# A change to a kernel

A Trainium2 kernel in Tile. Each change is traced through the code before it is run; then its result is given, and at the end why.

## The inputs

From the reference program:

~~~python
D_MODEL = 1024
BATCH = 1
SEQ = 512
DEPTH = 2
PLE_DIM = 256
N_MIXERS = 4
GROUP_W = 256
MIX_W = N_MIXERS * GROUP_W
EPS = 1e-6
CONV_K = 4
RET_HEADS = 4
RET_HD = GROUP_W // RET_HEADS
RET_CHUNK = 128
ROPE_BASE = 10000.0
LRU_BLOCKS = 4
LRU_BW = GROUP_W // LRU_BLOCKS
LRU_C = 8.0
S5_GW = 16
S5_GROUPS = GROUP_W // S5_GW
S5_STATE = 64
GDN_HEADS = 4
GDN_HD = GROUP_W // GDN_HEADS
GDN_CHUNK = 64
PEER_HEADS = 8
PEER_NKEYS = 128
PEER_N = PEER_NKEYS * PEER_NKEYS
PEER_DKEY = 128
PEER_HALF = PEER_DKEY // 2
PEER_TOPK = 16
PEER_BLOCK = 128
IN_SIZES = (GROUP_W, GROUP_W, GROUP_W, GROUP_W,
            GROUP_W, GROUP_W,
            GROUP_W,
            3 * GROUP_W, GDN_HEADS, GDN_HEADS, GROUP_W)
IN_W = sum(IN_SIZES)
IN_SPLITS = [int(c) for c in np.cumsum(IN_SIZES)[:-1]]
kernel_name = 'hybrid_retention_rglru_s5_gdn_peer'
~~~

The reference program's inputs, by name, type and shape:

~~~text
x: float32 [1, 512, 1024]
p: float32 [2, 1, 512, 256]
positions: int32 [1, 512]
mix_norm: float32 [2, 1024]
w_in: float32 [2, 1024, 2824]
ret_gn: float32 [2, 256]
lru_conv_w: float32 [2, 4, 256]
lru_conv_b: float32 [2, 256]
lru_w_a: float32 [2, 4, 64, 64]
lru_b_a: float32 [2, 256]
lru_w_x: float32 [2, 4, 64, 64]
lru_b_x: float32 [2, 256]
lru_lambda: float32 [2, 256]
s5_a_re: float32 [2, 16, 64]
s5_a_im: float32 [2, 16, 64]
s5_b_re: float32 [2, 16, 64, 16]
s5_b_im: float32 [2, 16, 64, 16]
s5_c_re: float32 [2, 16, 16, 64]
s5_c_im: float32 [2, 16, 16, 64]
s5_d: float32 [2, 256]
s5_log_dt: float32 [2, 16]
s5_glu_w: float32 [2, 256, 512]
s5_glu_b: float32 [2, 512]
gdn_conv_w: float32 [2, 4, 768]
gdn_a_log: float32 [2, 4]
gdn_dt_bias: float32 [2, 4]
gdn_norm: float32 [2, 64]
branch_norm: float32 [2, 4, 256]
w_out: float32 [2, 1024, 1024]
ffn_norm: float32 [2, 1024]
peer_wq: float32 [2, 1024, 1024]
peer_subkeys: float32 [2, 8, 2, 128, 64]
peer_u: float32 [2, 16384, 1024]
peer_v: float32 [2, 16384, 1024]
ple_norm: float32 [2, 1024]
ple_wg: float32 [2, 1024, 1024]
ple_wp: float32 [2, 256, 1024]
final_norm: float32 [1024]
~~~

## The kernel

This version passes the check below. Parts that the changes do not touch are left out, as marked.

~~~python
import math
from contextlib import ExitStack
import numpy as np
import concourse.bass as bass
import concourse.tile as tile
from concourse import mybir
from concourse._compat import with_exitstack
F32 = mybir.dt.float32
F32R = mybir.dt.float32r
I32 = mybir.dt.int32
U32 = mybir.dt.uint32
BF16 = mybir.dt.bfloat16
F16 = mybir.dt.float16
AF = mybir.ActivationFunctionType
ALU = mybir.AluOpType
AX = mybir.AxisListType
PSUM = bass.MemoryType.PSUM
DRAM = bass.MemoryType.DRAM
P = 128
T = 512
NTB = 4
D = 1024
KD = 8
L = 2
EPS = 1e-6
TWO_PI = 2.0 * math.pi
# ... lines 27 to 29 left out
    def __init__(self):
        self.off = {}
        self.parts = []
        self.n = 0
    def add(self, name, a):
        a = np.asarray(a, dtype=np.float32)
        assert a.shape[0] == P, (name, a.shape)
        self.off[name] = (self.n, a.shape[1:])
        flat = a.reshape(P, -1)
        self.parts.append(flat)
        self.n += flat.shape[1]
    def pack(self):
        return np.ascontiguousarray(np.concatenate(self.parts, axis=1))
def view(tl, fields, name):
    o, shp = fields[name]
    n = int(np.prod(shp)) if shp else 1
    ap = tl[:, o : o + n]
    if len(shp) == 2:
        ap = ap.rearrange("p (a b) -> p a b", a=shp[0])
    elif len(shp) == 3:
        ap = ap.rearrange("p (a b c) -> p a b c", a=shp[0], b=shp[1])
    elif len(shp) == 4:
        ap = ap.rearrange("p (a b c d) -> p a b c d", a=shp[0], b=shp[1], c=shp[2])
    return ap
# ... lines 54 to 64 left out
    lv = []
# ... lines 66 to 78 left out
LAMBDA_CD = [float((1.0 - 2.0 ** (-5.0 - h)) ** 128) for h in range(4)]
def col(v, n):
    return np.asarray(v).reshape(n, P).T
def rep(v):
    v = np.asarray(v).reshape(-1)
    return np.broadcast_to(v, (P, v.size))
def gain_vec(inp):
    f = Fields()
    for l in range(L):
        for k, n in (("mixg", "mix_norm"), ("ffng", "ffn_norm"), ("pleg", "ple_norm"), ("bng", "branch_norm")):
            f.add(k + str(l), col(np.asarray(inp[n])[l], 8))
    return f
# ... lines 91 to 111 left out
    def l2(a):
        a = np.broadcast_to(a[:, None, :], (16, 16, 64)) if a.ndim == 2 else a.transpose(0, 2, 1)
        return a.reshape(2, 8, 16, 64).transpose(1, 2, 0, 3).reshape(P, 128)
# ... lines 115 to 123 left out
def host_arrays(inp):
    A = {}
# ... lines 126 to 157 left out
    A = {k: np.ascontiguousarray(v) for k, v in A.items()}
    lay = {"a": ca.off, "b": cb.off, "g": gf.off, "l": lf[0].off, "s": sf[0].off}
    return A, lay
def drain(*gens):
    live = [[g, w] for g, w in gens]
    while live:
        for e in list(live):
            for _ in range(e[1]):
                try:
                    next(e[0])
                except StopIteration:
                    live.remove(e)
                    break
def banks(pp, tag, bufs):
    return lambda: pp.tile([P, T], F32, name="ps_" + tag, tag=tag, bufs=bufs)
class Z:
    def at(self, kd):
        return self.hi[:, kd, :], self.lo[:, kd, :]
class Mixed:
    def __init__(self, pool):
        self.pool, self.s, self.f = pool, {}, {}
    def tile(self, kc, part, dt):
        n = "zm%d%d" % (kc, part)
        return self.pool.tile([P, 2, T], dt, name=n, tag=n)
    def spare(self, kc, part):
        if (kc, part) not in self.s:
            self.s[kc, part] = self.tile(kc, part, F32)
        return self.s[kc, part]
    def at(self, kd):
        kc = kd // 2 * 2
        if kc not in self.f:
            self.f[kc] = [self.tile(kc, i, F32R) for i in range(2)]
        return [t[:, kd - kc, :] for t in self.f[kc]]
def ncols(f):
    return sum(int(np.prod(s)) for _, s in f.values())
class Ker:
    def __init__(self, ctx, tc, ap, lay):
# ... lines 195 to 197 left out
        self.V, self.A, self.G, self.PE = nc.vector, nc.scalar, nc.gpsimd, nc.tensor
        self.main = ctx.enter_context(tc.tile_pool(name="main", bufs=1))
        m = self.main
        self.ca = m.tile([P, ncols(lay["a"])], F32, name="ca")
        self.gv = m.tile([P, ncols(lay["g"])], F32, name="gv")
        self.pos = m.tile([P, NTB], I32, name="pos")
# ... lines 204 to 206 left out
    def load_consts(self):
        nc = self.nc
        nc.sync.dma_start(self.ca, self.ap["consts_a"])
        nc.sync.dma_start(self.gv, self.ap["gains"])
        nc.sync.dma_start(self.pos, self.ap["posT"])
        self.ident = self.c("ident")
    def c(self, n):
        if n in self.lay["a"]:
            return view(self.ca, self.lay["a"], n)
        return view(self.cb, self.lay["b"], n)
    def gain(self, n, l):
        return view(self.gv, self.lay["g"], n + str(l))
    def pool(self, c, n, side=None, **k):
        self.uid += 1
        k.setdefault("bufs", 1)
        if k.get("space") != DRAM:
            k["reuse_waits"] = "tile"
            if side:
                k["side"] = side
        return c.enter_context(self.tc.tile_pool(name="%s%d" % (n, self.uid), **k))
    def open_h(self, src, side):
        self.hctx = ExitStack()
        p = self.pool(self.hctx, "hp", side)
        self.h = p.tile([P, NTB, D], F32, name="h")
        for cs in (slice(0, 512), slice(512, 1024)):
            for tb in range(NTB):
                self.nc.sync.dma_start(self.h[:, tb, cs], src[tb * P : (tb + 1) * P, cs])
    def close_h(self):
        self.hctx.close()
        self.h = None
    def open_z(self, side):
# ... lines 238 to 240 left out
        z.hi = p.tile([P, KD, T], F32R, name="zhi")
        z.lo = p.tile([P, KD, T], F32R, name="zlo")
        z.rb = p.tile([P, T], F32, name="zrb")
        z.ss = p.tile([P, NTB, 4], F32, name="zss")
        z.s1 = p.tile([P, NTB], F32, name="zs1")
        z.rs = p.tile([P, NTB], F32, name="zrs")
        z.rsh = p.tile([P, NTB], F32, name="zrsh")
        z.pool, z.ctx = p, c
        return z
    def load_mix(self, pool, l):
        self.cb = pool.tile([P, ncols(self.lay["b"])], F32, name="cb")
        self.vec = pool.tile([P, ncols(self.lay["l"])], F32, name="vec")
        self.nc.sync.dma_start(self.vec, self.ap["lvec"][l])
        self.nc.sync.dma_start(self.cb, self.ap["consts_b"])
    def vv(self, n):
        return view(self.vec, self.lay["l"], n)
    def rsqrt(self, pool, out, x, n, tag):
        V = self.V
        y = out
        t = pool.tile([P, n], F32, name="rsq_t", tag=tag + "t")
        V.tensor_scalar(y.bitcast(I32), x.bitcast(I32), -0.5, 1597463007.0, op0=ALU.mult, op1=ALU.add)
        for _ in range(3):
            V.tensor_tensor(t, y, y, op=ALU.mult)
            V.scalar_tensor_tensor(t, t, -0.5, x, op0=ALU.mult, op1=ALU.mult)
            V.scalar_tensor_tensor(y, t, 1.5, y, op0=ALU.add, op1=ALU.mult)
    def reduce(self, x, g):
        self.V.tensor_reduce(g, x, axis=AX.X, op=ALU.add)
    def tt(self, out, a, b, op, eng=None):
        (eng or self.V).tensor_tensor(out, a, b, op=op)
    def mul(self, out, a, b, eng=None):
        (eng or self.V).tensor_tensor(out, a, b, op=ALU.mult)
    def add(self, out, a, b, eng=None):
        (eng or self.V).tensor_tensor(out, a, b, op=ALU.add)
    def sub(self, out, a, b, eng=None):
        (eng or self.V).tensor_tensor(out, a, b, op=ALU.subtract)
    def stt(self, out, a, s, b, op0, op1):
        self.V.scalar_tensor_tensor(out, a, s, b, op0=op0, op1=op1)
    def act(self, out, x, f, **k):
        self.A.activation(out, x, f, **k)
    def mm(self, out, l, r, start=True, stop=True):
        self.PE.matmul(out, l, r, start=start, stop=stop)
    def split(self, hi, lo, x, lo_eng=None):
        self.A.copy(hi, x)
        (lo_eng or self.V).tensor_tensor(lo, x, hi.bitcast(F32), op=ALU.subtract)
    def group3(self, out, lh, ll, rh, rl, first, last):
        self.mm(out, lh, rh, first, False)
        self.mm(out, lh, rl, False, False)
        self.mm(out, ll, rh, False, last)
    def z_cols(self, z, gain, i, bank, pool, squares=True):
        for kd in (2 * i, 2 * i + 1):
            ps = bank()
            for tb in range(NTB):
                self.PE.transpose(ps[:, tb * P : (tb + 1) * P], self.h[:, tb, kd * P : (kd + 1) * P], self.ident)
            self.act(z.hi[:, kd, :], ps, AF.Copy, scale=gain[:, kd : kd + 1])
            self.stt(z.lo[:, kd, :], ps, gain[:, kd : kd + 1], z.hi[:, kd, :].bitcast(F32), ALU.mult, ALU.subtract)
        if squares:
            for tb in range(NTB):
                sq = pool.tile([P, 256], F32, name="zsq", tag="zsq", bufs=1)
                self.act(sq, self.h[:, tb, 256 * i : 256 * i + 256], AF.Square, accum_out=z.ss[:, tb, i : i + 1])
    def z_all(self, z, gain, bank, pool):
        for i in range(4):
            self.z_cols(z, gain, i, bank, pool, False)
        for tb in range(NTB):
            sq = pool.tile([P, D], F32, name="zsqa", tag="zsqa")
            self.act(sq, self.h[:, tb, :], AF.Square, accum_out=z.s1[:, tb : tb + 1])
        self.z_scale(z, bank, pool, False)
    def z_scale(self, z, bank, pool, parts=True):
        V = self.V
# ... lines 309 to 313 left out
        ps = bank()
        for tb in range(NTB):
            b = pool.tile([P, P], F32, name="zbc", tag="zbc", bufs=2)
            V.tensor_copy(b, z.rs[:, tb : tb + 1].to_broadcast([P, P]))
            self.mm(ps[:, tb * P : (tb + 1) * P], b, self.ident)
        self.act(z.rb, ps, AF.Copy)
    WR = 2
    def proj(self, z, wap, blocks, pool, bank, wmax=256, lo_eng=None, per=2):
        nc = self.nc
        raws, sp = {}, {}
        NB = len(blocks)
        def load(x):
            i, hf = divmod(x, 2)
            if i >= NB:
                return
            c0, n = blocks[i][:2]
            r = pool.tile([P, 4, wmax], F32, name="wraw", tag="wraw", bufs=self.WR)
            nc.sync.dma_start(r[:, :, :n], wap[512 * hf : 512 * hf + 512, c0 : c0 + n].rearrange("(k p) c -> p k c", p=P))
            raws[x] = r
        def spl(x):
            if x // 2 >= NB:
                return
            n = blocks[x // 2][1]
            hi = pool.tile([P, 4, wmax], F32R, name="whi", tag="whi", bufs=3)
            lo = pool.tile([P, 4, wmax], F32R, name="wlo", tag="wlo", bufs=3)
            self.split(hi[:, :, :n], lo[:, :, :n], raws.pop(x)[:, :, :n], lo_eng)
            sp[x] = (hi, lo)
            load(x + self.WR)
# ... lines 342 to 347 left out
        for i, (c0, n, kind, cons) in enumerate(blocks):
            nj = n // P if kind == "C" else NTB
            for j in range(nj):
                ps = bank()
                for kd in range(KD):
# ... lines 353 to 356 left out
                    if kind == "C":
                        cs = slice(j * P, (j + 1) * P)
                        self.group3(ps, hi[:, cs], lo[:, cs], zh, zl, f, e)
                    else:
                        zs = slice(j * P, (j + 1) * P)
                        self.group3(ps[:, :n], zh[:, zs], zl[:, zs], hi[:, :n], lo[:, :n], f, e)
                    if kd == 3 and j == nj - 1:
                        spl(2 * i + 3)
                    if e:
                        cons(j, ps)
                        if j == 0:
                            spl(2 * i + 2)
                    if (kd + 1) % (per if kind == "C" else 2 * per) == 0:
                        yield
    def softplus(self, pool, out, x, n, tag):
        V = self.V
        e = pool.tile([P, n], F32, name="sp_e", tag=tag + "e")
        z = pool.tile([P, n], F32, name="sp_z", tag=tag + "z")
        z2 = pool.tile([P, n], F32, name="sp_z2", tag=tag + "z2")
        q = pool.tile([P, n], F32, name="sp_q", tag=tag + "q")
        self.stt(e, x, -1.0, x, ALU.mult, ALU.max)
        self.act(e, e, AF.Exp, scale=-1.0)
        V.tensor_scalar(z, e, 2.0, None, op0=ALU.add)
        V.reciprocal(z, z)
# ... lines 381 to 388 left out
    def conv(self, out, ps, w, b=None):
        if b is None:
            self.V.tensor_scalar(out, ps, w[:, 3:4], None, op0=ALU.mult)
        else:
            self.V.tensor_scalar(out, ps, w[:, 3:4], b, op0=ALU.mult, op1=ALU.add)
        for s in (1, 2, 3):
            self.stt(out[:, s:], ps[:, : T - s], w[:, 3 - s : 4 - s], out[:, s:], ALU.mult, ALU.add)
    def d_alloc(self, pool, cpool):
        self.dc = cpool.tile([P, 6, T], F32, name="dc")
        self.dba = pool.tile([P, NTB, 8], F32, name="dba")
        self.sdg = pool.tile([P, NTB, 256], F32, name="sdg")
    def scaled(self, ps):
        x = self.cvpool.tile([P, T], F32, name="cvx", tag="cvx", bufs=1)
        self.mul(x, ps, self.z.rb)
        return x
    def d_cons_qkv(self, b0):
        def f(j, ps):
            b = b0 + j
            y = self.dc[:, b, :]
            self.conv(y, self.scaled(ps), self.vv("gdn_cw")[:, b, :])
            self.act(y, y, AF.Silu)
        return f
    def d_cons_g(self, tb, ps):
        rs = self.z.rs[:, tb : tb + 1]
        self.V.tensor_scalar(self.dba[:, tb, :], ps[:, 0:8], rs, None, op0=ALU.mult)
        self.act(self.sdg[:, tb, :], ps[:, 8:264], AF.Silu, scale=rs)
    def gen_D(self, pool, sp, bank):
        c = self.c
        V, G, A = self.V, self.G, self.A
        H = 4
        t16 = lambda n: pool.tile([P, NTB, H], F32, name=n)
        f16 = lambda t: t.rearrange("p a b -> p (a b)")
        bc = lambda t, n: t.unsqueeze(2).to_broadcast([P, t.shape[1], n])
        r4 = lambda t: t.rearrange("p (a b) -> p a b", a=4)
        fl = lambda t: t.rearrange("p a b -> p (a b)")
        beta, la, eg, es = t16("dbeta"), t16("dla"), t16("deg"), t16("des")
        xx = t16("dxx")
        ea = pool.tile([P, H], F32, name="dea")
        self.act(beta, self.dba[:, :, 0:4], AF.Tanh, scale=0.5)
        V.tensor_scalar(beta, beta, 0.5, 0.5, op0=ALU.mult, op1=ALU.add)
        self.act(ea, self.vv("gdn_alog"), AF.Exp)
        self.add(xx, self.dba[:, :, 4:8], self.vv("gdn_dtb").unsqueeze(1).to_broadcast([P, NTB, H]))
        self.softplus(pool, f16(la), f16(xx), 16, "dsp")
        self.stt(la, la, -1.0, ea.unsqueeze(1).to_broadcast([P, NTB, H]), ALU.mult, ALU.mult)
        yield
        ps = bank()
        self.mm(ps[:, 0:16], c("tri"), f16(la))
        self.mm(ps[:, 16:32], c("mEE")[:, 0], f16(la))
        for i in range(8):
            lab = pool.tile([P, 2, 64], F32, name="dlab", tag="dlab", bufs=2)
            G.tensor_copy(lab, f16(la)[:, 2 * i : 2 * i + 2].unsqueeze(2).to_broadcast([P, 2, 64]))
            self.mm(ps[:, 32 + 2 * i : 34 + 2 * i], fl(lab), c("blkind"))
        cdb = pool.tile([P, NTB, 2, 2], F32, name="dcdb")
        self.act(f16(eg), ps[:, 0:16], AF.Exp)
        self.act(f16(es), ps[:, 16:32], AF.Exp)
        self.act(cdb.rearrange("p a b c -> p (a b c)"), ps[:, 32:48], AF.Exp)
        yield
        S = pool.tile([P, 2, P], F32, name="dS")
# ... lines 447 to 449 left out
        ss, rs = pool.tile([P, NTB, 8], F32, name="dss"), pool.tile([P, NTB, 8], F32, name="drs")
        sc = pool.tile([P, 6, NTB, H], F32, name="dsc")
        qks, vbs = [], []
        for tb in range(NTB):
            ts = slice(tb * P, (tb + 1) * P)
            qk = sp.tile([P, 8, 64], F32, name="dqk", tag="dqk", bufs=4)
            vb = pool.tile([P, 256], F32, name="dvb", tag="dvb", bufs=4)
            ps = bank()
            for b in range(4):
                self.PE.transpose(ps[:, b * P : (b + 1) * P], self.dc[:, b, ts], self.ident)
            self.act(fl(qk), ps, AF.Copy)
            sq = sp.tile([P, 8, 64], F32, name="dsq", tag="dnk", bufs=2)
            G.tensor_tensor(sq, qk, qk, op=ALU.mult)
# ... lines 463 to 465 left out
            for b in range(2):
                self.PE.transpose(ps2[:, b * P : (b + 1) * P], self.dc[:, 4 + b, ts], self.ident)
            self.mul(r4(vb), r4(ps2[:, 0:256]), bc(beta[:, tb, :], 64))
            qks.append(qk)
# ... lines 470 to 481 left out
        def prep(tb):
            qk, vb = qks[tb], vbs[tb]
            t4 = lambda n, s: pool.tile([P] + s, F32, name=n, tag=n, bufs=4)
            kT = t4("dkT", [4, 2, P])
            kbg, kde = t4("dkbg", [256]), t4("dkde", [256])
            for hf in range(2):
                nk = sp.tile([P, 2, 256], F32, name="dnk", tag="dnk", bufs=2)
# ... lines 489 to 492 left out
                for i in range(2):
                    for b in range(2):
                        self.PE.transpose(ps[:, (2 * i + b) * P : (2 * i + b + 1) * P], nk[:, i, b * P : (b + 1) * P], self.ident)
                self.act(kT[:, 2 * hf : 2 * hf + 2].rearrange("p a b c -> p (a b c)"), ps, AF.Copy)
                yield
            self.mul(r4(kbg), qk[:, 4:8, :], bc(sc[:, 2, tb], 64), G)
# ... lines 499 to 501 left out
        def inverse(tb, hp):
            kT, kbg, kde, vb = tk[tb]
            fl2 = lambda t: t.rearrange("p a b c -> p (a b c)")
            la2 = la[:, tb, 2 * hp : 2 * hp + 2].unsqueeze(2).to_broadcast([P, 2, P])
            m2 = lambda a: a.unsqueeze(1).to_broadcast([P, 2, P])
            m4 = lambda n: c(n).unsqueeze(2).to_broadcast([P, 2, 2, P])
            quad = lambda n, b=4: pool.tile([P, 2, 2, P], F32, name=n, tag=n, bufs=b)
            pr = [slice(0, 64), slice(64, 128)]
            lam = quad("dX")
            self.mul(lam[:, 0], m2(c("mEE")[:, 0]), la2, G)
            self.mul(lam[:, 1], m2(c("tri")), la2, G)
            E = quad("dE")
            aT = pool.tile([P, 2, P], F32, name="daT", tag="daT", bufs=8)
            ps = bank()
            self.mm(ps[:, 0:256], c("tri"), fl(lam[:, 0]))
            self.mm(ps[:, 256:512], c("mEE")[:, 0], fl(lam[:, 1]))
            self.act(fl2(E), ps, AF.Exp)
            yield
            self.mul(aT, E[:, 1], m2(c("tri")), G)
            self.mul(E, E, m4("mEE"), G)
            for h in range(2):
                ps = bank()
                kn, kb, qn = kT[pr[h], 0, hp], kT[pr[h], 1, hp], kT[pr[h], 2, hp]
                self.mm(ps[:, 0:128], kb, kn)
                self.mm(ps[:, 128:256], kn, kb)
                self.mm(ps[:, 256:384], kn, qn)
                self.mul(E[:, :, h], ps[:, 0:256].rearrange("p (a b) -> p a b", a=2), E[:, :, h])
                self.mul(aT[:, h], ps[:, 256:384], aT[:, h])
            yield
            X = quad("dX")
            self.mul(X, E, m4("nlv"))
            self.add(X, X, self.ident.unsqueeze(1).unsqueeze(1).to_broadcast([P, 2, 2, P]), G)
            Tm, Mm, Lm = X[:, 0], X[:, 1], E[:, 0]
            yield
            for lv in range(5):
                ps = bank()
                for h in range(2):
                    self.mm(ps[:, h * P : (h + 1) * P], Lm[:, h, :], Mm[:, h, :])
                AT = pool.tile([P, 2, P], F32, name="dAT", tag="dAT", bufs=4)
                self.mul(AT, ps[:, 0:256].rearrange("p (a b) -> p a b", a=2), m2(c("lvT")[:, lv]))
                yield
                ps = bank()
                for h in range(2):
                    if lv < 4:
                        self.mm(ps[:, h * P : (h + 1) * P], AT[:, h, :], Tm[:, h, :])
                    self.mm(ps[:, 256 + h * P : 256 + (h + 1) * P], Tm[:, h, :], AT[:, h, :])
                if lv < 4:
                    self.sub(fl2(X), fl2(X), ps)
                else:
                    self.sub(fl(Mm), fl(Mm), ps[:, 256:512])
                yield
            U = pool.tile([P, P], F32, name="dU", tag="dU", bufs=6)
            wT = pool.tile([P, P], F32, name="dwT", tag="dwT", bufs=6)
            ps = bank()
            for h in range(2):
                hs = slice(128 * hp + 64 * h, 128 * hp + 64 * h + 64)
                self.mm(ps[:, 64 * h : 64 * h + 64], Mm[:, h, :], vb[:, hs])
                self.mm(ps[pr[h], 128:256], kbg[:, hs], Mm[:, h, :])
            self.act(U, ps[:, 0:128], AF.Copy)
            self.act(wT, ps[:, 128:256], AF.Copy)
            res[tb, hp] = (U, wT, aT)
            yield
        def state(tb, hp):
            kT, kbg, kde, vb = tk[tb]
            U, wT, aT = res[tb, hp]
            pr = [slice(0, 64), slice(64, 128)]
            hc = slice(128 * hp, 128 * hp + 128)
            vn = pool.tile([P, P], F32, name="dvn", tag="dvn", bufs=2)
            G.memset(vn[64:128, :], 0.0)
            for c2 in range(2):
                rw = pr[c2]
                ps = bank()
                self.mm(ps[rw, 0:128], wT[:, rw], S[:, hp, :])
                self.sub(vn[rw, :], U[rw, :], ps[rw, 0:128])
                yield
                ps = bank()
# ... lines 578 to 580 left out
                for h in range(2):
                    self.mm(ps2[rw, pr[h]], aT[:, h, rw], vn[:, pr[h]], False, h == 1)
                for h in range(2):
                    self.stt(S[pr[h], hp, pr[h]], S[pr[h], hp, pr[h]], cdb[pr[h], tb, hp, c2 : c2 + 1], ps[pr[h], pr[h]], ALU.mult, ALU.add)
                self.act(self.oD[rw, tb, hc], ps2[rw, 0:128], AF.Copy)
                yield
        def both(*gs):
            live = list(gs)
            while live:
                for g in list(live):
                    try:
                        next(g)
                    except StopIteration:
                        live.remove(g)
                        continue
                    yield
        def st(tb):
            yield from both(state(tb, 0), state(tb, 1))
        def seq(*gs):
            for g in gs:
                yield from g
# ... lines 602 to 604 left out
        def tail(t0, n):
# ... lines 606 to 608 left out
            sq = fl(pool.tile([P, 2, P], F32, name="dsqo", tag="dAT", bufs=4)).unsqueeze(1)
            sm = lambda k, w: pool.tile([P, w], F32, name=k, tag=k + str(n), bufs=2)
# ... lines 611 to 615 left out
            yield
            self.mul(o16, o16, r16.unsqueeze(2).to_broadcast([P, m, 64]))
            self.mul(o, o, sg)
            for t in range(n):
# ... lines 620 to 623 left out
            for t in range(n):
                self.act(o[:, t], o[:, t], AF.Copy, scale=r1[:, t : t + 1])
            yield
            for j in range(2):
                ps = bank()
                for t in range(n):
                    self.PE.transpose(ps[:, t * P : (t + 1) * P], o[:, t, j * P : (j + 1) * P], self.ident)
                g = self.gain("bng", self.l)[:, 6 + j : 7 + j]
                cs = slice(t0 * P, (t0 + n) * P)
                zh, zl = self.zm.at(6 + j)
                self.act(zh[:, cs], ps[:, : n * P], AF.Copy, scale=g)
                self.stt(zl[:, cs], ps[:, : n * P], g, zh[:, cs].bitcast(F32), ALU.mult, ALU.subtract)
                yield
        sg = self.sdg.rearrange("p t (h e) -> p (t h) e", e=64)
        self.mul(sg, sg, self.vv("gdn_norm").unsqueeze(1).to_broadcast([P, 16, 64]), G)
        yield from both(inverse(2, 0), inverse(2, 1), inverse(3, 0), inverse(3, 1), seq(st(0), st(1)))
        yield from both(st(2), tail(0, 1))
        yield from both(st(3), seq(tail(1, 1), tail(2, 1)))
        yield from tail(3, 1)
    def sincos(self, pool, sn, cs, ang, n, tag):
        V = self.V
        k = pool.tile([P, n], F32, name="scK", tag=tag)
        V.tensor_scalar(k, ang, 1.0 / TWO_PI, 12582912.0, op0=ALU.mult, op1=ALU.add)
        V.tensor_scalar(k, k, 12582912.0, None, op0=ALU.subtract)
        self.stt(cs, k, -CW1, ang, ALU.mult, ALU.add)
        self.stt(cs, k, -CW2, cs, ALU.mult, ALU.add)
        V.tensor_scalar(cs, cs, 3.1415925, -3.1415925, op0=ALU.min, op1=ALU.max)
        self.act(sn, cs, AF.Sin)
        self.stt(cs, cs, -1.0, cs, ALU.mult, ALU.min)
        V.tensor_scalar(cs, cs, 0.5 * math.pi, None, op0=ALU.add)
        self.act(cs, cs, AF.Sin)
    def rope_tables(self, dst, pool):
        self.rsin = dst.tile([P, NTB, 32], F32, name="rsin")
        self.rcos = dst.tile([P, NTB, 32], F32, name="rcos")
        fl = lambda t: t.rearrange("p a b -> p (a b)")
        pf = pool.tile([P, NTB], F32, name="posf")
        ang = pool.tile([P, NTB, 32], F32, name="ropea")
        self.V.tensor_copy(pf, self.pos)
        for tb in range(NTB):
            self.V.tensor_scalar(ang[:, tb, :], self.c("invf"), pf[:, tb : tb + 1], None, op0=ALU.mult)
        self.sincos(pool, fl(self.rsin), fl(self.rcos), fl(ang), 128, "ropek")
    def a_alloc(self, pool):
        self.aq = pool.tile([P, NTB, 256], F32, name="aq")
        self.ak = pool.tile([P, NTB, 256], F32, name="ak")
        self.av = pool.tile([P, NTB, 256], F32, name="av")
        self.ag = pool.tile([P, NTB, 256], F32, name="ag")
    def a_cons(self, what):
        def f(tb, ps):
# ... lines 672 to 675 left out
            dst = {"q": self.aq, "k": self.ak, "v": self.av}[what][:, tb, :]
            self.act(dst, ps[:, :256], AF.Copy, scale=rs)
            if what == "v":
                return
            V, G = self.V, self.G
            x = dst.rearrange("p (a b c) -> p a b c", a=4, b=2)
            t1, t2 = x[:, :, 0, :], x[:, :, 1, :]
            cs = self.rcos[:, tb].unsqueeze(1).to_broadcast([P, 4, 32])
            sn = self.rsin[:, tb].unsqueeze(1).to_broadcast([P, 4, 32])
            m = [self.cvpool.tile([P, 4, 32], F32, name="am%d" % i, tag="am%d" % i, bufs=1) for i in range(4)]
            self.mul(m[0], t1, cs)
            self.mul(m[1], t2, sn, G)
            self.mul(m[2], t1, sn)
            self.mul(m[3], t2, cs, G)
            self.sub(t1, m[0], m[1])
            self.add(t2, m[2], m[3], G)
        return f
    def gen_A(self, pool, bank, out):
        V, G, c = self.V, self.G, self.c
        r4 = lambda t: t.rearrange("p (a b) -> p a b", a=4)
        fl = lambda t: t.rearrange("p a b -> p (a b)")
        pr = [slice(0, 64), slice(64, 128)]
        S = pool.tile([P, 2, P], F32, name="aS")
        V.memset(S, 0.0)
        for tb in range(NTB):
            kd = pool.tile([P, 256], F32, name="akd", tag="akd", bufs=2)
            self.mul(r4(kd), r4(self.ak[:, tb]), c("kdec").unsqueeze(2).to_broadcast([P, 4, 64]), G)
            ps = bank()
            for b in range(4):
                self.PE.transpose(ps[:, b * P : (b + 1) * P], (self.aq, self.ak)[b // 2][:, tb, (b % 2) * P : (b % 2 + 1) * P], self.ident)
            qkT = self.zm.spare(0, 0)[:, tb % 2, :].rearrange("p (a b) -> p a b", a=4)
            self.act(fl(qkT), ps, AF.Copy)
            yield
            sT = self.zm.spare(0, 1)[:, tb % 2, :].rearrange("p (a b) -> p a b", a=4)
# ... lines 710 to 720 left out
            for h in range(4):
                self.mm(po[:, 64 * h : 64 * h + 64], sT[:, h, :], self.av[:, tb, 64 * h : 64 * h + 64])
            self.mul(r4(out[:, tb]), r4(ps[:, 0:256]), c("qdec").unsqueeze(2).to_broadcast([P, 4, 64]))
            self.add(out[:, tb], out[:, tb], po[:, 0:256])
            if tb < NTB - 1:
# ... lines 726 to 730 left out
        mu = pool.tile([P, 16], F32, name="amu")
        va = pool.tile([P, 16], F32, name="ava")
        rs = pool.tile([P, 16], F32, name="ars")
        sq = self.zm.spare(0, 1).rearrange("p a (b c) -> p (a b) c", c=64)
        b16 = lambda t: t.unsqueeze(2).to_broadcast([P, 16, 64])
        self.reduce(o16, mu)
        V.tensor_scalar(mu, mu, 1.0 / 64, None, op0=ALU.mult)
        self.sub(o16, o16, b16(mu))
        self.act(sq, o16, AF.Square)
        self.reduce(sq, va)
        V.tensor_scalar(va, va, 1.0 / 64, EPS, op0=ALU.mult, op1=ALU.add)
        self.rsqrt(pool, rs, va, 16, "a16")
        self.mul(o16, o16, b16(rs))
        self.mul(self.ag, self.ag, self.vv("retgn").unsqueeze(1).to_broadcast([P, NTB, 256]), G)
        yield
        self.mul(out, out, self.ag, G)
        yield
    def b_alloc(self, pool):
        self.xb = pool.tile([P, 2, T], F32, name="xb")
        self.lg = pool.tile([P, 2, T], F32, name="lg")
    def b_cons_x(self, j, ps):
        self.conv(self.xb[:, j, :], self.scaled(ps), self.vv("lru_cw")[:, j, :], self.vv("lru_cb")[:, j : j + 1])
    def b_cons_g(self, j, ps):
        self.mul(self.lg[:, j, :], ps, self.z.rb)
    def gen_B(self, l, pool, bank, y):
        V, G = self.V, self.G
        w = pool.tile([P, 2, 2, P], F32, name="lruw")
        self.nc.sync.dma_start(w, self.ap["lru_w"][l])
        t2 = lambda n: pool.tile([P, 2], F32, name=n)
# ... lines 760 to 768 left out
        one = lambda n: pool.tile([P, T], F32, name=n, tag=n)
        for j in range(2):
# ... lines 771 to 777 left out
            self.act(it, ps, AF.Tanh, scale=0.5, bias=bx[:, j : j + 1])
            self.act(a[:, j], rt, AF.Exp, scale=nc8[:, j : j + 1], bias=nc8[:, j : j + 1])
            self.act(th[:, j], rt, AF.Tanh, scale=c8[:, j : j + 1], bias=c8[:, j : j + 1])
            yield
# ... lines 782 to 794 left out
    def finish_B(self, pool, bank, y):
        V = self.V
        sq = self.zm.spare(2, 1)
        self.act(sq, y, AF.Square)
        ones = pool.tile([P, P], F32, name="bones")
        V.memset(ones, 1.0)
        ps = bank()
# ... lines 802 to 804 left out
        ss = pool.tile([P, NTB], F32, name="bss")
        rs = pool.tile([P, NTB], F32, name="brs")
# ... lines 807 to 809 left out
        ps = bank()
        for tb in range(NTB):
            rb = pool.tile([P, P], F32, name="brb", tag="brb", bufs=2)
            V.tensor_scalar(rb, ones, rs[:, tb : tb + 1], None, op0=ALU.mult)
            self.mm(ps[:, tb * P : (tb + 1) * P], rb, self.ident)
        yield
        for j in range(2):
# ... lines 817 to 822 left out
    def finish_T(self, pool, bank, o, kc, tag):
        V = self.V
        ss = pool.tile([P, NTB], F32, name="fss" + tag)
        rs = pool.tile([P, NTB], F32, name="frs" + tag)
        sq = pool.tile([P, 256], F32, name="fsq", tag="fsq")
# ... lines 828 to 843 left out
    def c_alloc(self, pool):
        self.su = pool.tile([P, 2, T], F32, name="su")
    def c_cons(self, j, ps):
        self.mul(self.su[:, j, :], ps, self.z.rb)
    TOFF = [int(v) for v in np.cumsum([0, 2048, 2560, 1024, 2048, 8])]
    def c_views(self, p):
        self.W2 = p[0].rearrange("p (k b r g n) -> p k b r g n", k=4, b=2, r=2, g=2)
        self.CA = p[1].rearrange("p (r q j c) -> p r q j c", r=2, q=8, j=5)
        self.Kb = p[2].rearrange("p (b j c) -> p b j c", b=2, j=4)
        self.E4 = p[3].rearrange("p (r q m) -> p r q m", r=2, q=8)
        self.r4 = p[4]
    def c_load(self, pool, Td):
        p = []
        for i in range(5):
            t = pool.tile([P, self.TOFF[i + 1] - self.TOFF[i]], F32, name="s5t%d" % i, tag="s5t%d" % i)
            self.nc.sync.dma_start(t, Td[:, self.TOFF[i] : self.TOFF[i + 1]])
            p.append(t)
        self.c_views(p)
    def cmul(self, orr, oi, ar, ai, br, bi, t1, t2, eng=None, conj=False):
        self.mul(t1, ar, br)
        self.mul(t2, ai, bi)
        (self.add if conj else self.sub)(orr, t1, t2)
        self.mul(t1, ar, bi, eng)
        self.mul(t2, ai, br, eng)
        (self.sub if conj else self.add)(oi, t1, t2, eng)
    def gen_Cprep(self, l, pool, bank, Td):
        V, G, nc = self.V, self.G, self.nc
        nv = ncols(self.lay["s"])
        raw = pool.tile([P, max(nv, 1024)], F32, name="s5raw", tag="s5raw")
        nc.sync.dma_start(raw, self.ap["s5vec"][l])
        fv = lambda n: view(raw, self.lay["s"], n)
        par = pool.tile([P, 2], F32, name="s5par")
        o = self.lay["b"]["par"][0]
        nc.sync.dma_start(par, self.ap["consts_b"][:, o : o + 2])
        vec = pool.tile([P, 2], F32, name="s5dv")
        o = self.lay["l"]["s5d"][0]
        nc.sync.dma_start(vec, self.ap["lvec"][l][:, o : o + 2])
        N = 136
        t = lambda n, s=[N]: pool.tile([P] + s, F32, name=n)
        p = [pool.tile([P, self.TOFF[i + 1] - self.TOFF[i]], F32, name="s5p%d" % i, tag="s5p%d" % i) for i in range(2)]
# ... lines 884 to 960 left out
        p.append(pool.tile([P, max(nv, 1024)], F32, name="s5p2", tag="s5raw")[:, 0:1024])
# ... lines 962 to 983 left out
        p.append(pool.tile([P, 2048], F32, name="s5p3", tag="s5p0"))
# ... lines 985 to 1000 left out
    def gen_C(self, l, pool, bank, out):
        V, G, nc = self.V, self.G, self.nc
        gw = pool.tile([P, 2, 512], F32, name="gluw")
        nc.sync.dma_start(gw, self.ap["glu_w"][l].rearrange("(k p) c -> p k c", p=P))
        D0 = pool.tile([P, 8, P], F32, name="sD0", tag="sD0")
# ... lines 1006 to 1008 left out
        X = [sp8(4, 0), sp8(4, 1)]
        s1, s2 = (pool.tile([P, 2, T], F32, name=n) for n in ("sx1", "sx2"))
        v8 = lambda t: t.rearrange("p a (b c) -> p (a b) c", b=4)
        xms = v8(s1).rearrange("p (a b) c -> p a b c", a=2)
        fl = lambda t: t.rearrange("p a b -> p (a b)")
# ... lines 1014 to 1030 left out
        Z = pool.tile([P, 2, 8, P], F32, name="sZ", tag="s5t0")
# ... lines 1032 to 1060 left out
        zbs = pool.tile([P, 2, T], F32, name="szb", tag="sD0")
# ... lines 1062 to 1072 left out
    PS, PG = 2000, 2000
    GS = 32768.0
    NA = 52
    CLEN = [16, 8, 5, 4, 3, 2, 2, 2] + [1] * 8
    def u_mm(self, z, bank, hi, lo, out, per=KD):
        ps = bank()
        for kd in range(KD):
            self.group3(ps, hi[:, kd, :], lo[:, kd, :], z.hi[:, kd, :], z.lo[:, kd, :], kd == 0, kd == KD - 1)
            if (kd + 1) % per == 0 and kd < KD - 1:
                yield
        self.mul(out, ps, z.rb)
        self.act(out, out, AF.Gelu_apprx_tanh)
    def gen_ahead(self, l, z, pool, bank, Ad):
        nc = self.nc
        raws, sp = {}, {}
        def load(a):
            if a < self.NA:
                raws[a] = pool.tile([P, KD, P], F32, name="uraw", tag="uraw", bufs=2)
                nc.sync.dma_start(raws[a], self.ap["uT"][l, a])
        def spl(a):
            if a < self.NA:
                hi = pool.tile([P, KD, P], F32R, name="uhi", tag="uhi", bufs=2)
                lo = pool.tile([P, KD, P], F32R, name="ulo", tag="ulo", bufs=2)
                self.split(hi, lo, raws.pop(a), self.G)
                sp[a] = (hi, lo)
# ... lines 1098 to 1101 left out
        for a in range(self.NA):
            load(a + 2)
            spl(a + 1)
            o = pool.tile([P, T], F32, name="aout", tag="aout", bufs=2)
# ... lines 1106 to 1108 left out
    def top16(self, pool, val, idx, src, n):
        V = self.V
        tmp = pool.tile([P, P], F32, name="tk_tmp", tag="tk_tmp", bufs=2)
        V.max(val(0), src)
        V.max_index(idx(0), val(0), src)
        V.match_replace(tmp[:, :n], val(0), src, -3.0e38)
        V.max(val(1), tmp[:, :n])
        V.max_index(idx(1), val(1), tmp[:, :n])
    def topk_tables(self, pool):
        G = self.G
        starts = np.cumsum([0] + self.CLEN)
        self.t_start = pool.tile([P, 16, P], BF16, name="t_start")
        self.t_len = pool.tile([P, 16, P], BF16, name="t_len")
        self.t_row = pool.tile([P, 16, P], BF16, name="t_row")
        for a in range(16):
            G.memset(self.t_start[:, a], float(starts[a]))
            G.memset(self.t_len[:, a], float(self.CLEN[a - 1]) if a else 0.0)
            G.memset(self.t_row[:, a], float(a))
        self.t_iota = pool.tile([P, P, 8], BF16, name="t_iota")
        self.V.tensor_copy(self.t_iota, self.c("iota").unsqueeze(2).to_broadcast([P, P, 8]))
    def gen_select(self, pool, rpool, bank_s, qT, subT, tb, res):
        V, G = self.V, self.G
        H = 8
        starts = np.cumsum([0] + self.CLEN)
        ts = slice(tb * P, (tb + 1) * P)
        t2 = lambda n, s, d=F32, b=1: pool.tile([P] + s, d, name=n, tag=n, bufs=b)
        fl = lambda t: t.rearrange("p a b -> p (a b)")
# ... lines 1136 to 1183 left out
        def tree(x, out, eng):
            n = 16
            while n > 2:
                n //= 2
                eng.tensor_tensor(x[:, 0:n], x[:, 0 : 2 * n : 2], x[:, 1 : 2 * n : 2], op=ALU.add)
            eng.tensor_tensor(out, x[:, 0], x[:, 1], op=ALU.add)
        M = t2("tM", [16, P], BF16)
        W = t2("tW", [16, P], BF16)
# ... lines 1192 to 1205 left out
        ps = bank_s()
        for i in range(3):
            self.PE.transpose(ps[:, i * P : (i + 1) * P], fl(sel[:, i]), self.ident)
        ii = rpool.tile([P, 2, P], BF16, name="tii", tag="tii", bufs=2)
        gh, gl = (rpool.tile([P, P], F16, name=n, tag=n, bufs=2) for n in ("tgh", "tgl"))
# ... lines 1211 to 1215 left out
    def gen_gates(self, pool, bank_g, tb, res, Gd):
        V, G, nc = self.V, self.G, self.nc
        NB = 8
        ii, gh, gl = res[tb]
        def onehots(t0):
            t3 = lambda n: pool.tile([P, P, NB], F16, name=n, tag=n, bufs=2)
            o1, o2, oh, ol = t3("to1"), t3("to2"), t3("toh"), t3("tol")
            over = lambda x: x[:, t0 : t0 + NB].unsqueeze(1).to_broadcast([P, P, NB])
            self.tt(o1, self.t_iota, over(ii[:, 0]), ALU.is_equal)
            self.mul(oh, o1, over(gh), G)
            self.tt(o2, self.t_iota, over(ii[:, 1]), ALU.is_equal)
            self.mul(ol, o1, over(gl))
            return o2, oh, ol
        nxt = onehots(0)
        yield
        for t0 in range(0, P, NB):
# ... lines 1232 to 1234 left out
            if t0 % 32 == 0:
                stg = pool.tile([P, P, 32], F32, name="tstg", tag="tstg", bufs=2)
# ... lines 1237 to 1247 left out
    def peer(self, l, z, sides, prep=None):
        nc = self.nc
        so, sn = sides
        with ExitStack() as c0:
            dr = self.pool(c0, "pdr", space=DRAM)
            Gd = dr.tile([P, 16, P, 32], F32, name="Gd")
            Ad = dr.tile([self.NA, P, T], F32, name="Ad")
            cq = c0.enter_context(ExitStack())
            wp = self.pool(cq, "fw", sn)
            def cons(b0):
                def f(j, ps):
                    self.mul(qT[:, b0 + j, :], ps, z.rb)
                return f
            pj = self.proj(z, self.ap["wq"][l], [(256 * i, 256, "C", cons(2 * i)) for i in range(4)], wp, lambda: qbank())
            self.take(pj, 2)
            with ExitStack() as c1:
                qp = self.pool(c1, "qp", so)
                qT = qp.tile([P, 8, T], F32, name="qT")
                subT = qp.tile([P, 8, P], F32, name="subT")
# ... lines 1267 to 1272 left out
                with ExitStack() as c2:
# ... lines 1274 to 1281 left out
                    S = lambda tb: self.gen_select(ks, kp, bs, qT, subT, tb, res)
# ... lines 1283 to 1324 left out
    def gen_dense(self, l, z, rpool, mpool, bank_u, bank_v, Gd, Ad):
        V, G, nc = self.V, self.G, self.nc
        NC = P
        gts, Ws, acts, us, vs = {}, {}, {}, {}, {}
        def load_u(a):
            if a >= NC:
                return
            if a < self.NA:
                t = rpool.tile([P, T], F32, name="dact", tag="dact", bufs=4)
                nc.sync.dma_start(t, Ad[a])
                acts[a] = t
            else:
                r = pool.tile([P, KD, P], F32, name="uraw", tag="uraw", bufs=3)
                nc.sync.dma_start(r, self.ap["uT"][l, a])
                us[a] = r
        def load_v(a):
            if a >= NC:
                return
            r = rpool.tile([P, D], F32, name="vraw", tag="vraw", bufs=3)
            nc.sync.dma_start(r, self.ap["v"][l, a])
            vs[a] = r
        def load_g(a):
            if a >= NC or a % 4:
                return
            t = rpool.tile([P, 16, 4, 32], F32, name="dg", tag="dg", bufs=2)
            nc.sync.dma_start(t.rearrange("p b a t -> p b (a t)"), Gd[:, :, a : a + 4, :].rearrange("p b a t -> p b (a t)"))
            gts[a // 4] = t
        def split_u(a):
            if a >= NC or a < self.NA:
                return
            r = us.pop(a)
            hi = pool.tile([P, KD, P], F32R, name="uhi", tag="uhi", bufs=2)
            lo = pool.tile([P, KD, P], F32R, name="ulo", tag="ulo", bufs=2)
            self.split(hi, lo, r, G)
            us[a] = (hi, lo)
        def split_v(a):
            if a >= NC:
                return
            r = vs.pop(a)
            hi = pool.tile([P, D], F32R, name="vhi", tag="vhi", bufs=4)
            lo = pool.tile([P, D], F32R, name="vlo", tag="vlo", bufs=4)
            self.split(hi, lo, r)
            vs[a] = (hi, lo)
        def up(a):
            if a >= NC:
                return
            if a >= self.NA:
                t = rpool.tile([P, T], F32, name="dact", tag="dact", bufs=4)
# ... lines 1373 to 1378 left out
            hi = pool.tile([P, T], F32R, name="whi", tag="whi", bufs=4)
            lo = pool.tile([P, T], F32R, name="wlo", tag="wlo", bufs=4)
            self.split(hi, lo, t)
            Ws[a] = (hi, lo)
        def down(a0, dh):
            ds = slice(dh * 512, dh * 512 + 512)
            for tb in range(NTB):
                ps = bank_v()
                ts = slice(tb * P, (tb + 1) * P)
                for a in (a0, a0 + 1):
                    (wh, wl), (vh, vl) = Ws[a], vs[a]
                    self.group3(ps, wh[:, ts], wl[:, ts], vh[:, ds], vl[:, ds], a == a0, a == a0 + 1)
                self.add(self.h[:, tb, ds], self.h[:, tb, ds], ps)
# ... lines 1392 to 1421 left out
    PD, PC, BD = 0, 0, 4
    R0, R1, RC, RA = 2, 1.3, 0.4, 0.4
    def mixer(self, l, z, Td, gain, opened, sides, prep=None):
# ... lines 1425 to 1427 left out
        with ExitStack() as c0:
# ... lines 1429 to 1439 left out
            with ExitStack() as c1:
# ... lines 1441 to 1460 left out
                D = self.gen_D(dp, dcp, bd)
                def d1():
                    while not self.d_prepared:
                        self.take(D, 1)
                        yield
# ... lines 1466 to 1470 left out
            self.oD = self.pool(c0, "od", sa).tile([P, NTB, 256], F32, name="oD")
# ... lines 1472 to 1476 left out
                def c_():
                    yield from self.gen_C(l, cp, bj, oC)
                    yield from self.finish_T(cp, bj, oC, 4, "C")
                def a_():
                    yield from self.gen_A(cp, bj, oA)
                    yield from self.finish_T(cp, bj, oA, 0, "A")
                def b_():
                    yield from self.gen_B(l, cp, bj, yB)
                    yield from self.finish_B(cp, bj, yB)
# ... lines 1486 to 1500 left out
    def take(g, n):
        for _ in range(n):
            next(g, None)
    def residual(self, z, wap, pool):
        def cons(i):
            def f(tb, ps):
                hs = self.h[:, tb, 256 * i : 256 * i + 256]
                self.add(hs, hs, ps[:, 0:256])
            return f
        return self.proj(z, wap, [(256 * i, 256, "T", cons(i)) for i in range(4)], pool, lambda: self.rbank(), per=4)
    def blockwise(self, pj, znew, gain, bank, pool, first=2):
        self.take(pj, first)
        for i in range(4):
            self.take(pj, 1)
            if i and znew is not None:
                self.z_cols(znew, gain, i - 1, bank, pool)
            self.take(pj, 3)
        self.take(pj, 1)
        if znew is not None:
            self.z_cols(znew, gain, 3, bank, pool)
            self.z_scale(znew, bank, pool)
    def ple(self, l, z, znew, gain, out):
        nc = self.nc
        with ExitStack() as c:
# ... lines 1525 to 1528 left out
            praw = sp.tile([P, 2, T], F32, name="praw")
            nc.sync.dma_start(praw, self.ap["pT"][l].rearrange("(k p) t -> p k t", p=P))
            wraw = sp.tile([P, 2, D], F32, name="wpraw")
            nc.sync.dma_start(wraw, self.ap["ple_wp"][l].rearrange("(k p) c -> p k c", p=P))
            ph, pl = sp.tile([P, 2, T], F32R, name="ph"), sp.tile([P, 2, T], F32R, name="pl")
            wh, wl = sp.tile([P, 2, D], F32R, name="wph"), sp.tile([P, 2, D], F32R, name="wpl")
            bq, bt = banks(pp, "q", 2), banks(pp, "t", 2)
            if znew is None:
                self.fn = sp.tile([P, D], F32, name="fnorm")
                nc.sync.dma_start(self.fn, self.ap["fnorm"])
                self.fs = sp.tile([P, NTB, 4], F32, name="fns")
            def cons(i):
                def f(tb, ps):
                    tg = sp.tile([P, 256], F32, name="tg", tag="tg", bufs=3)
                    self.act(tg, ps[:, 0:256], AF.Tanh, scale=z.rsh[:, tb : tb + 1])
                    p2 = bq()
                    cs, ts = slice(256 * i, 256 * i + 256), slice(tb * P, (tb + 1) * P)
                    for k in range(2):
                        self.group3(p2[:, 0:256], ph[:, k, ts], pl[:, k, ts], wh[:, k, cs], wl[:, k, cs], k == 0, k == 1)
                    hs = self.h[:, tb, cs]
                    self.stt(tg, tg, 1.0, p2[:, 0:256], ALU.add, ALU.mult)
                    self.stt(hs, tg, 0.5, hs, ALU.mult, ALU.add)
                    if znew is None:
                        self.final(sp, i, tb, out)
# ... lines 1553 to 1559 left out
    def blockwise2(self, pj, *a):
        def g():
            yield
            yield from pj
        self.blockwise(g(), *a)
    def final(self, pool, i, tb, out):
        V = self.V
        sq = pool.tile([P, 256], F32, name="fsq", tag="fsq", bufs=2)
# ... lines 1568 to 1570 left out
        s1 = pool.tile([P, 1], F32, name="fs1", tag="fs1", bufs=2)
        rs = pool.tile([P, 1], F32, name="frs", tag="frs", bufs=2)
# ... lines 1573 to 1575 left out
        for cs in (slice(0, 512), slice(512, 1024)):
            o = pool.tile([P, 512], F32, name="oo", tag="oo", bufs=4)
            self.stt(o, self.h[:, tb, cs], rs, self.fn[:, cs], ALU.mult, ALU.mult)
            self.nc.sync.dma_start(out[tb * P : (tb + 1) * P, cs], o)
    def run(self, out):
        nc = self.nc
        self.dr = self.pool(self.ctx, "dr", space=DRAM)
        Td = [self.dr.tile([P, self.TOFF[5]], F32, name="Td%d" % l) for l in range(L)]
# ... lines 1584 to 1593 left out
        for l in range(L):
            a, b = l % 2, 1 - l % 2
            def opened():
                zs[b] = self.open_z(side[b])
                self.open_h(hsrc, side[b])
                return zs[b]
# ... lines 1600 to 1604 left out
            if not last:
                hsrc = self.dr.tile([T, D], F32, name="Hd%d" % l)
# ... lines 1607 to 1614 left out
def tile_trunk(ctx, tc, out, ap, lay):
    with ExitStack() as c:
        Ker(c, tc, ap, lay).run(out)
def kernel(**inputs):
# ... lines 1619 to 1623 left out
    for name, a in A.items():
        arrays[f"in_{name}_dram"] = a
        ap[name] = nc.dram_tensor(f"in_{name}_dram", a.shape, mybir.dt.from_np(a.dtype), kind="ExternalInput").ap()
    out = nc.dram_tensor("out_0_dram", (1, T, D), F32, kind="ExternalOutput").ap()
# ... lines 1628 to 1632 left out
~~~

## The check

Each version is built for the chip and then run in the instruction-level simulator with its race detector on. The run must end, and the outputs must be finite and agree with the reference within bounds. A version can fail by a data race, a semaphore race, a deadlock, NaN or inf, wrong values, a read of memory that it has not written, or a refusal by the build. The simulator fills memory that was never written with NaN and refuses most reads of bytes that still belong to an earlier tile. Tile gives a tile its slot at its first write; tiles of one tag take their slots in the order in which the code first writes them, while other ready work may be reordered; a deadlock over slots is found when the kernel is built.

## Change 1, to the kernel above

~~~diff
--- before.py
+++ after.py
@@ -501,55 +501,56 @@
             yield
         def inverse(tb, hp):
             kT, kbg, kde, vb = tk[tb]
-            fl2 = lambda t: t.rearrange("p a b c -> p (a b c)")
             la2 = la[:, tb, 2 * hp : 2 * hp + 2].unsqueeze(2).to_broadcast([P, 2, P])
             m2 = lambda a: a.unsqueeze(1).to_broadcast([P, 2, P])
-            m4 = lambda n: c(n).unsqueeze(2).to_broadcast([P, 2, 2, P])
             quad = lambda n, b=4: pool.tile([P, 2, 2, P], F32, name=n, tag=n, bufs=b)
             pr = [slice(0, 64), slice(64, 128)]
-            lam = quad("dX")
-            self.mul(lam[:, 0], m2(c("mEE")[:, 0]), la2, G)
-            self.mul(lam[:, 1], m2(c("tri")), la2, G)
+            h2 = lambda t: t.rearrange("p (a b) -> p a b", a=2)
+            low = c("mEE")[:, 0]
+            lam = quad("dX")[:, 0]
+            self.mul(lam, m2(low), la2, G)
             E = quad("dE")
             aT = pool.tile([P, 2, P], F32, name="daT", tag="daT", bufs=8)
             ps = bank()
-            self.mm(ps[:, 0:256], c("tri"), fl(lam[:, 0]))
-            self.mm(ps[:, 256:512], c("mEE")[:, 0], fl(lam[:, 1]))
-            self.act(fl2(E), ps, AF.Exp)
-            yield
-            self.mul(aT, E[:, 1], m2(c("tri")), G)
-            self.mul(E, E, m4("mEE"), G)
+            self.mm(ps[:, 0:256], c("tri"), fl(lam))
+            self.act(fl(E[:, 1]), ps[:, 0:256], AF.Exp)
+            yield
+            self.mul(E[:, 0], E[:, 1], m2(low), G)
             for h in range(2):
                 ps = bank()
                 kn, kb, qn = kT[pr[h], 0, hp], kT[pr[h], 1, hp], kT[pr[h], 2, hp]
                 self.mm(ps[:, 0:128], kb, kn)
-                self.mm(ps[:, 128:256], kn, kb)
-                self.mm(ps[:, 256:384], kn, qn)
-                self.mul(E[:, :, h], ps[:, 0:256].rearrange("p (a b) -> p a b", a=2), E[:, :, h])
-                self.mul(aT[:, h], ps[:, 256:384], aT[:, h])
+                self.mm(ps[:, 128:256], qn, kn)
+                self.mul(E[:, :, h], h2(ps[:, 0:256]), E[:, :, h])
             yield
             X = quad("dX")
-            self.mul(X, E, m4("nlv"))
+            Tm, Mm, Lm = X[:, 0], X[:, 1], E[:, 0]
+            self.mul(Tm, Lm, m2(c("nlv")[:, 0]), G)
+            ps = bank()
+            for i in range(2):
+                for h in range(2):
+                    self.PE.transpose(ps[:, (2 * i + h) * P : (2 * i + h + 1) * P], E[:, i, h, :], self.ident)
+            self.mul(Mm, h2(ps[:, 0:256]), m2(c("nlv")[:, 1]))
+            self.mul(aT, h2(ps[:, 256:512]), m2(c("tri")))
             self.add(X, X, self.ident.unsqueeze(1).unsqueeze(1).to_broadcast([P, 2, 2, P]), G)
-            Tm, Mm, Lm = X[:, 0], X[:, 1], E[:, 0]
             yield
             for lv in range(5):
                 ps = bank()
                 for h in range(2):
                     self.mm(ps[:, h * P : (h + 1) * P], Lm[:, h, :], Mm[:, h, :])
                 AT = pool.tile([P, 2, P], F32, name="dAT", tag="dAT", bufs=4)
-                self.mul(AT, ps[:, 0:256].rearrange("p (a b) -> p a b", a=2), m2(c("lvT")[:, lv]))
+                self.mul(AT, h2(ps[:, 0:256]), m2(c("lvT")[:, lv]))
                 yield
                 ps = bank()
                 for h in range(2):
-                    if lv < 4:
-                        self.mm(ps[:, h * P : (h + 1) * P], AT[:, h, :], Tm[:, h, :])
-                    self.mm(ps[:, 256 + h * P : 256 + (h + 1) * P], Tm[:, h, :], AT[:, h, :])
+                    self.mm(ps[:, h * P : (h + 1) * P], Tm[:, h, :], AT[:, h, :])
+                self.sub(fl(Mm), fl(Mm), ps[:, 0:256])
+                yield
                 if lv < 4:
-                    self.sub(fl2(X), fl2(X), ps)
-                else:
-                    self.sub(fl(Mm), fl(Mm), ps[:, 256:512])
-                yield
+                    ps = bank()
+                    for h in range(2):
+                        self.PE.transpose(ps[:, h * P : (h + 1) * P], Mm[:, h, :], self.ident)
+                    self.act(fl(Tm), ps[:, 0:256], AF.Copy)
             U = pool.tile([P, P], F32, name="dU", tag="dU", bufs=6)
             wT = pool.tile([P, P], F32, name="dwT", tag="dwT", bufs=6)
             ps = bank()
~~~

### Trace

1. The diff, hunk by hunk (one hunk, inside `inverse`).
- `fl2` and `m4` are removed; `h2` and `low = c("mEE")[:, 0]` are added.
- `lam` becomes half 0 of a `dX` tile; the `lam[:, 1]` product and its matmul are removed. Exp writes `E[:, 1]` from `ps[:, 0:256]`.
- `E[:, 0] = E[:, 1] * low` on GpSimd; the early writes of `aT` are removed.
- Per head: matmuls `kb,kn` and `qn,kn`; one multiply into `E[:, :, h]`.
- `Tm` comes from GpSimd; four PE transposes of `E` fill one new bank; `Mm` and `aT` are read from that bank; the identity add stays.
- Level loop: the `Tm` update is replaced by a transpose of `Mm` and a ScalarE copy. It takes one more `bank()` for lv < 4, and the `yield` moves before it.

2. The decay matrix. The builder of the constants is left out, so `tri`, `mEE`, `nlv` and `lvT` are read from their use. `self.mm(ps[:, 0:16], c("tri"), f16(la))` gives `eg`, a cumulative sum, so tri[k,i] = 1 for k ≤ i within a chunk. `mEE[:, 0]` gives `es`, the suffix sum, so low[k,j] = 1 for k > j within a chunk.
Old half 0: ps[i,h,j] = Σ_k tri[k,i] low[k,j] la[k,h], the sum over j < k ≤ i. Old half 1: Σ_k low[k,i] tri[k,j] la[k,h], the sum over i < k ≤ j. That is the transpose of half 0 for any pair of masks. So new `E[:, 1]` is D = exp(old half 0), and old `E[:, 1]` was Dᵀ.

3. Can the unmasked `E[:, 1]` overflow? Where no k satisfies j < k ≤ i, the sum is 0 and exp gives 1. Elsewhere `la` is `-softplus * ea`, which is ≤ 0, so D ≤ 1. The product with q·k is finite before `tri` masks it, and no inf × 0 arises.

4. `Lm` and `aT`. Old `E[:, 0]` = D · mEE[:,0] · (kbᵀkn), and new `E[:, 0]` is the same product. `self.mul(E[:, 0], E[:, 1], m2(low), G)` is written before the in-place multiply of `E[:, :, h]`. It therefore reads unscaled D, and Tile tracks that write-after-read.
Old aT[j,i] = (kn_j·qn_i) · Dᵀ[j,i] · tri[j,i], taken from `E[:, 1]` before the mask. New: `mm(ps[:, 128:256], qn, kn)` gives [i,j] = qn_i·kn_j. `h2(ps[:, 0:256])` has shape [P,2,128], with a = 0 matching `E[:, 0, h]` and a = 1 matching `E[:, 1, h]`. The transposes land at columns (2i+h)·128: (0,0)→0, (0,1)→128, (1,0)→256, (1,1)→384. So `ps[:, 256:512]` holds the transposed `E[:, 1]` for h = 0, 1, and the `tri` multiply gives old `aT`, diagonal included.

5. Starting `Tm` and `Mm`. Old `X[:, a, h] = E[:, a, h] * nlv[:, a]`. New `Tm = Lm * nlv[:, 0]` is identical. Old `Mm` = Dᵀ · mEE[:,1] · (knᵀkb) · nlv[:,1]; new `Mm` = Lᵀ · nlv[:,1], with Lᵀ = Dᵀ · lowᵀ · (knᵀkb). These agree if mEE[:,1] = lowᵀ on the support of nlv[:,1]. The constant is unseen. The old loop is a block inversion only with `Tm` = `Mm`ᵀ (step 6), which is the same relation. Both halves of `X` are written before `self.add(X, X, ...)` reads them.

6. The level loop. `mm(out, l, r)` is lᵀr. AT = (LᵀM) ∘ lvT. Old updates: T −= ATᵀ·T and M −= Tᵀ·AT. With T = Mᵀ, (Tᵀ·AT)ᵀ = ATᵀ·T, so new T equals new Mᵀ and the transpose replaces the matmul.
- lv = 0: `Tm` from step 5 feeds the matmul, `Mm` is updated from `ps[:, 0:256]`, then `Mm` is transposed and `Tm` is rewritten.
- lv = 2: `Tm` is the transpose of the `Mm` left by lv = 1.
- lv = 4: `Mm` is updated with no transpose; `U` and `wT` use only `Mm`.
Column h·128 of the bank matches `fl(Mm)` and `fl(Tm)`, whose layout is (h, 128).

7. Unwritten reads. `lam` half 1 is never written, and `fl(lam)` reads only half 0. Exp reads 0:256, which the `tri` matmul wrote. The per-head bank has 0:128 and 128:256 written and 0:256 read. The four-transpose bank has all 512 columns written. The level banks write and read 0:256. `aT` gets its first write later than before, still ahead of `res[tb, hp] = (U, wT, aT)`. Each read has a writer under its own name.

8. Legality. The GpSimd operands `lam`, `low`, `la2`, `E`, `Tm`, `Lm`, `nlv` and `X` are all in SBUF; the Trainium skill, PSUM — Partial Sum Buffer, bars GpSimd from PSUM. The multiplies into `Mm` and `aT` and the subtraction run on VectorE with one PSUM input each. The transposes read fp32 SBUF [128,128] and write fp32 into an F32 bank. Every matmul has `start=True, stop=True`, so no accumulation group is shared. The 64-row operands on partitions 0–63 and 64–127 keep one `bank()` per h, so different row tiles do not share a bank.

9. Same-bank readers and GpSimd neighbours. The four-transpose bank is read by two VectorE instructions only, after all four writes. The `Tm` bank has only a ScalarE reader. On GpSimd, `self.mul(Tm, ...)` and `self.add(X, X, ...)` use the same partitions per core. The add also depends on the VectorE write of `Mm`, which Tile tracks. No explicit semaphore existed in the removed lines.

10. Slots. Do the extra banks close a cycle?
- PSUM: each new bank is written and fully read inside one segment, before the next `yield`. For example, the transposes and `self.act(fl(Tm), ...)` follow the `yield` and come before the next level's `bank()`. Each slot's release depends only on instructions earlier in program order, whatever the bank count.
- `dX` (bufs=4), four interleaved `inverse` generators: four `lam` tiles take slots in segment 1 and are released by the `tri` matmul in that segment. Four `X` tiles follow in segment 3.
- `dE`: four live tiles, each last read at lv = 4, as before.
- `dAT`: one live tile per generator across one `yield`, four in all.
- `daT`: 8 tiles in 8 slots.
No tag or size changes, so SBUF use is the same.

11. Yield count. There are three yields before the loop, two per level and one at the end, 14 both before and after the change. The interleaving with `seq(st(0), st(1))` and with the counts in `mixer` is unchanged, and so is the first-write order of `dU` and `dwT`.

12. Weighing. The algebra matches at `Lm`, `aT`, `Tm` and every level, differing only by fp32 rounding. No unwritten read, illegal operand or slot cycle was found. The riskiest new access is the read of `ps[:, 256:512]` into `aT` from an unmasked `E[:, 1]`. It is closed by `self.mul(aT, h2(ps[:, 256:512]), m2(c("tri")))` together with the bound in step 3. The remaining doubt is the unseen form of `mEE[:, 1]` and `nlv`. The forecast is a pass.

Verdict before the run: it passes the check (chance of passing: 88 in 100).

### Result

The version passed the check.

## Why change 1 passed

A near version failed with a data race:

~~~text
PsumBankConflict: PSUM bank conflict (core 0): PE WRITE(ps_d_1813) and the earlier PE WRITE(ps_d_1813) both use PSUM bank 6, partitions 0-31, and nothing orders them: the earlier instruction is PE instruction #868 and engine PE is only synchronized with PE instructions through #857. PSUM collision: two Tensor Engine matmuls from different row tiles (stationary operands at SBUF partitions 0 and 64, tiling mode 64x128) write the same PSUM bank quadrant (partitions 0-127 and 0-127) without ordering. The PE array runs different row tiles of one tiling mode concurrently; on trn2 this is NRT error 1004 (PSUM_COLLISION) at 4 or more fp32 columns per matmul and silently wrong sums at 1-2 columns.
[cut]
~~~

From that version to this one:

~~~diff
--- before.py
+++ after.py
@@ -502,5 +502,4 @@
         def inverse(tb, hp):
             kT, kbg, kde, vb = tk[tb]
-            fl2 = lambda t: t.rearrange("p a b c -> p (a b c)")
             la2 = la[:, tb, 2 * hp : 2 * hp + 2].unsqueeze(2).to_broadcast([P, 2, P])
             m2 = lambda a: a.unsqueeze(1).to_broadcast([P, 2, P])
@@ -518,10 +517,10 @@
             yield
             self.mul(E[:, 0], E[:, 1], m2(low), G)
-            ps = bank()
             for h in range(2):
+                ps = bank()
                 kn, kb, qn = kT[pr[h], 0, hp], kT[pr[h], 1, hp], kT[pr[h], 2, hp]
-                self.mm(ps[:, h * P : (h + 1) * P], kb, kn)
-                self.mm(ps[:, 256 + h * P : 256 + (h + 1) * P], qn, kn)
-            self.mul(fl2(E), ps, fl2(E))
+                self.mm(ps[:, 0:128], kb, kn)
+                self.mm(ps[:, 128:256], qn, kn)
+                self.mul(E[:, :, h], h2(ps[:, 0:256]), E[:, :, h])
             yield
             X = quad("dX")
~~~

The change holds most narrowly at the per-head key matmuls in `inverse`. `kT[pr[h], ...]` puts head 0's operands on partitions 0-63 and head 1's on 64-127, so the two heads are different row tiles of the PE array, and each output covers all 128 partitions.

The rule comes from the Trainium skill, PSUM — Partial Sum Buffer: different row tiles may not write one bank at the same time, and software must keep them apart. Program order on the PE does not separate them, and disjoint columns do not either.

The line that keeps it right is `ps = bank()` inside `for h in range(2):`, which gives each head its own PSUM tile. The kernel before the change had the same protection.

The near version took one `bank()` above the loop and wrote both heads into it, at `h * P` and `256 + h * P`. Its message reports two unordered PE writes to `ps_d_1813` in bank 6, with stationary operands at SBUF partitions 0 and 64 in tiling mode 64x128. Apart from the `fl2` helper, the two versions differ only in this loop, whose operands start at partitions 0 and 64, so the pair is a head 0 matmul and a head 1 matmul. The message and the skill page agree on error 1004 at 4 or more columns; these matmuls write 128. A chip run of either version: not run.

The trace in hindsight. Step 8 decided it: "keep one `bank()` per h, so different row tiles do not share a bank", the line the near version lacked. Steps 4 and 6 carried the algebra. The 14 yields of step 11 recount as 3 + 2 × 5 + 1 in both versions.

Steps 2 and 5 inferred `tri`, `mEE` and `nlv` from their use, since the constants are left out. Steps 10 and 11 could not see the bank count and the interleaving in `mixer`, and argued from program order and the unchanged yield count. The pass settles these for the check: the values agree within bounds, so the doubt over `mEE[:, 1]` and `nlv` closes, and the build found no slot cycle.

To carry over. When a change regroups matmul outputs into PSUM banks, read the start partition of each matmul's operands. Matmuls of fewer than 128 rows in one tiling mode that start at different partitions, such as 0 and 64, and would write the same PSUM bank quadrant need separate PSUM tiles or an explicit ordering, even at disjoint columns.
